# A change to a kernel

A Trainium2 kernel in Tile for eight cores. Each change is traced through the code before it is run; then its result is given, and at the end why.

## The inputs

From the reference program:

~~~python
D_MODEL = 1024
BATCH = 1
SEQ = 1024
DEPTH = 1
GLA_HEADS = 4
GLA_DK = 64
GLA_DV = 128
GLA_RANK = 16
GLA_TAU = 16.0
GLA_CHUNK = 16
DIFF_HEADS = 4
DIFF_DH = 64
DIFF_DV = 2 * DIFF_DH
Q_BLOCK = 128
ALIBI_MAX_BIAS = 8.0
D_FF = 2816
EPS = 1e-6
N_BRANCH = 2
N_MOD = 9
GLA_KW = GLA_HEADS * GLA_DK
GLA_VW = GLA_HEADS * GLA_DV
DIFF_QW = DIFF_HEADS * 2 * DIFF_DH
DIFF_VW = DIFF_HEADS * DIFF_DV
IN_SIZES = (GLA_KW, GLA_KW, GLA_VW, GLA_VW, GLA_RANK, DIFF_QW, DIFF_QW, DIFF_VW, N_BRANCH * D_MODEL)
IN_COLS = GLA_KW * 2 + GLA_VW * 2 + GLA_RANK + DIFF_QW * 2 + DIFF_VW + N_BRANCH * D_MODEL
kernel_name = "hybrid_gla_diffattn_macaron_adaln"
_drawn_inputs = setup_float32
def setup_float32(seed: int = 0) -> dict:
    key = jax.random.key(0)
    ks = jax.random.split(key, 24)
    L, D = DEPTH, D_MODEL
    nrm = jax.random.normal
    def gain(k, n):
        return 1.0 + 0.02 * nrm(k, (L, n), jnp.float32)
    return {
        "x": nrm(ks[0], (BATCH, SEQ, D), jnp.float32),
        "c": nrm(ks[1], (BATCH, D), jnp.float32),
        "w_ada": nrm(ks[2], (L, D, N_MOD * D), jnp.float32) * (0.5 * D ** -0.5),
        "b_ada": 0.02 * nrm(ks[3], (L, N_MOD * D), jnp.float32),
        "ffn1_norm": gain(ks[4], D),
        "ffn1_w_in": nrm(ks[5], (L, D, 2 * D_FF), jnp.float32) * D ** -0.5,
        "ffn1_w_out": nrm(ks[6], (L, D_FF, D), jnp.float32) * D_FF ** -0.5,
        "mix_norm": gain(ks[7], D),
        "w_in": nrm(ks[8], (L, D, IN_COLS), jnp.float32) * D ** -0.5,
        "gla_alpha_w2": nrm(ks[9], (L, GLA_RANK, GLA_KW), jnp.float32) * GLA_RANK ** -0.5,
        "gla_alpha_b": 0.1 * nrm(ks[10], (L, GLA_KW), jnp.float32),
        "gla_head_norm": gain(ks[11], GLA_DV),
        "diff_lq1": 0.1 * nrm(ks[12], (L, DIFF_DH), jnp.float32),
        "diff_lk1": 0.1 * nrm(ks[13], (L, DIFF_DH), jnp.float32),
        "diff_lq2": 0.1 * nrm(ks[14], (L, DIFF_DH), jnp.float32),
        "diff_lk2": 0.1 * nrm(ks[15], (L, DIFF_DH), jnp.float32),
        "diff_head_norm": gain(ks[16], DIFF_DV),
        "w_branch_a": nrm(ks[17], (L, GLA_VW, D), jnp.float32) * GLA_VW ** -0.5,
        "w_branch_b": nrm(ks[18], (L, DIFF_VW, D), jnp.float32) * DIFF_VW ** -0.5,
        "w_out": nrm(ks[19], (L, D, D), jnp.float32) * D ** -0.5,
        "ffn2_norm": gain(ks[20], D),
        "ffn2_w_in": nrm(ks[21], (L, D, 2 * D_FF), jnp.float32) * D ** -0.5,
        "ffn2_w_out": nrm(ks[22], (L, D_FF, D), jnp.float32) * D_FF ** -0.5,
        "final_norm": 1.0 + 0.02 * nrm(ks[23], (D,), jnp.float32),
    }
def setup_float32(seed=0):
    import zlib
    import numpy as np
    out = dict(_drawn_inputs(seed))
    spreads = {}
    factors = {'b_ada': 2.951,
     'ffn1_norm': 8.0,
     'mix_norm': 8.0,
     'gla_alpha_b': 8.0,
     'gla_head_norm': 23.342,
     'diff_lq1': 7.387,
     'diff_lk1': 3.125,
     'diff_lq2': 64.0,
     'diff_lk2': 6.233,
     'diff_head_norm': 64.0,
     'ffn2_norm': 30.442,
     'final_norm': 8.42}
    for name, (base, spread) in spreads.items():
        noise = np.random.default_rng([zlib.crc32(name.encode()), seed]).standard_normal(out[name].shape)
        drawn = base * np.exp(spread * noise) if base else spread * noise
        out[name] = __import__('jax').numpy.asarray(drawn.astype(out[name].dtype))
    for name, factor in factors.items():
        out[name] = (out[name] * factor).astype(out[name].dtype)
    return out
def setup_inputs():
    return {k: jnp.asarray(v).astype(jnp.bfloat16) for k, v in setup_float32(0).items()}
~~~

## The kernel

This version passes the check below. Parts that the changes do not touch are left out, as marked.

~~~python
import numpy as np
from concourse import mybir, bass
from concourse.libnrt import (
    TRN2_NUM_CORES_PER_NODE as NODE,
    PhysicalAddress,
    get_dma_mask_from_physical,
    logical_to_physical_core_id,
)
from concourse.kernels.custom_comms.operand import DstId, remote_transfer
BF = mybir.dt.bfloat16
HF = mybir.dt.float16
F32 = mybir.dt.float32
I16 = mybir.dt.int16
AF = mybir.ActivationFunctionType
OP = mybir.AluOpType
G = [list(range(8))]
SYNC = mybir.DependencyInfo(mybir.DependencyClass.Sync, mybir.DependencyReason.DATA)
EPS = 1e-6
# ... lines 19 to 34 left out
class Plan:
    def __init__(self, caps):
        self.caps, self.ops, self.users, self.tag = caps, [], {}, {}
    def op(self, fn, eng, deps=(), use=(), new=(), after=0):
# ... lines 39 to 43 left out
        o["names"] = [n for _, n in new]
        self.ops.append(o)
        return o
    def run(self):
        ops = self.ops
        succ = [[] for _ in ops]
# ... lines 50 to 66 left out
        def est(o, e):
# ... lines 68 to 70 left out
            for tag in set(o["new"]):
                need, busy = o["new"].count(tag), sorted(tokens(tag))
                spare = self.caps[tag] - need
                if len(busy) > spare:
                    t = max(t, busy[len(busy) - spare - 1] + 100)
            return t
        while todo:
# ... lines 78 to 89 left out
            t, fin, i, e = min((c for c in cand if c[2] == i), key=lambda c: (c[1], c[3]))
            o = ops[i]
            o["on"] = e
            start[i], end[i] = t, fin
            free[e] = fin
# ... lines 95 to 102 left out
def kernel(tc, ins, outs):
    nc = tc.nc
    V, S, P, T = nc.vector, nc.scalar, nc.gpsimd, nc.tensor
    pid = nc.sync.partition_id()
    z = nc.sync.snap(pid % 2)
    def put(cc, sem, dst_of, out_of, in_of, acquire):
        for arm in tc.SwitchCoreId([mybir.EngineType.Pool], n=4 * NODE):
# ... lines 110 to 116 left out
            if d is not None:
                pd, m = mask(rank, d)
                cc.remote_dma_fused(
                    [
                        remote_transfer(
# ... lines 122 to 125 left out
                            dst=out_of(rank),
# ... lines 127 to 132 left out
    class Link:
        def __init__(self, bufs):
            self.bufs = bufs
            self.ctx = tc.collective(replica_groups=G, shared_outs=[b for g in bufs for b in (g if isinstance(g, list) else [g])] + [dmy[:]], sems=len(bufs) + 1)
            self.cc = self.ctx.__enter__()
            self.passed = self.cc.remote_sem_update_broadcast(self.cc.sems[-1]).ins
        def cast(self, i, src, **how):
            cc = self.cc
            inc = cc.remote_dma_broadcast_einops(self.bufs[i], src, remote_sem=cc.sems[i], **how)
            cc.wait_inc(cc.sems[i], inc, acquire=[self.bufs[i]])
        def swap(self, i, src):
            cc = self.cc
            put(cc, cc.sems[i], lambda r: r ^ 1, lambda r: self.bufs[i], lambda r: src, [self.bufs[i]])
        def close(self):
            self.cc.wait_inc(self.cc.sems[-1], self.passed.remote_sem_inc(), acquire=[dmy[:]])
            self.ctx.__exit__(None, None, None)
        def to_root(self, i, slot, src):
            cc = self.cc
            put(cc, cc.sems[i], lambda r: 0 if r else None, slot, lambda r: src, self.bufs[i])
    with (
        tc.sbuf_pool(name="sb", bufs=1) as sb,
        tc.psum_pool(name="ps", bufs=1) as pp,
        tc.manual_schedule(),
    ):
        def big():
            return pp.tile([128, 2, 512], F32, name="big", tag="big", bufs=2)
        def sm(shape=(128, 512), dt=F32):
            return pp.tile(list(shape), dt, name="sm", tag="sm", bufs=4)
        def ring(shape):
            return sb.tile(list(shape), BF, name="w", tag="w", bufs=22)
        def s4(shape, dt=F32):
            return sb.tile(list(shape), dt, name="s4", tag="s4", bufs=4)
        def s2(shape, dt=BF):
            return sb.tile(list(shape), dt, name="s2", tag="s2", bufs=5)
        def st(n=8):
            return sb.tile([128, n], F32, name="st", tag="st", bufs=16)
# ... lines 169 to 176 left out
        S.dma_start(out=crow[:], in_=vec(ins["c"]))
        S.dma_start(out=rows1[0:8, :], in_=vec(ins["ffn1_norm"]))
        S.dma_start(out=rows1[8:24, :], in_=vec(ins["b_ada"], 0, 16))
        x2 = sb.tile([128, 2, 1024], BF, name="x2", tag="X4a")
        nc.sync.dma_start(out=x2[:, 0, :], in_=ins["x"][0, bass.ds(pid * 128, 128), :])
        adaA = sb.tile([128, 8, 256], BF, name="adaA", tag="X4c")
        adaA_dma = nc.sync.dma_start(out=adaA[:], in_=wada[0, :, bass.ds(pid * 256, 256)].rearrange("(k p) f -> p k f", p=128))
        nc.sync.dma_start(out=x2[:, 1, :], in_=ins["x"][0, bass.ds(nc.s_assert_within(pid * 128 + 128 - z * 256, 0, 896), 128), :])
# ... lines 185 to 197 left out
        def ffn_in_piece(W, c):
# ... lines 199 to 203 left out
            else:
                t = [ring((128, 8, 256))[:] for _ in range(2)]
# ... lines 206 to 233 left out
        nc.sync.dma_start(out=tab[:], in_=table[bass.ds(pid, 1), :].squeeze(0).partition_broadcast(128))
# ... lines 235 to 241 left out
        for i in range(4):
            n = 256 if i < 3 else 128
            t = ring((128, 8, n))
            ld(out=t[:], in_=wada[0, :, bass.ds(pid * 896 + (2048 + i * 256), n)].rearrange("(k p) f -> p k f", p=128))
            adaB.append(t)
        f1i += [ffn_in_piece(F1, c) for c in range(4, 6)]
        f1o = load_rows(ins["ffn1_w_out"], 11)
        ones = sb.tile([128, 128], BF, name="ones")
        mh = sb.tile([128, 8], F32, name="mh")
        epsc = sb.tile([128, 1], F32, name="epsc")
        V.memset(ones[:], 1.0)
        V.memset(mh[:], -0.5)
        V.memset(epsc[:], EPS)
        ident = sb.tile([128, 128], BF, name="ident")
        P.affine_select(out=ident[:], in_=ones[:], pattern=[[-1, 128]], compare_op=OP.is_equal, fill=0.0, base=0, channel_multiplier=1)
        identh = sb.tile([128, 128], HF, name="identh")
        V.tensor_copy(out=identh[:], in_=ident[:])
        cmask = sb.tile([128, 128], I16, name="cmask")
        ones16 = sb.tile([128, 128], I16, name="ones16")
        P.memset(ones16[:], 1)
        P.affine_select(out=cmask[:], in_=ones16[:], pattern=[[1, 128]], compare_op=OP.is_ge, fill=0.0, base=0, channel_multiplier=-1)
        def rstd(out, ssq, n, w):
            t = sb.tile([128, w], F32, name="rst%d" % w, tag="rst%d" % w, bufs=2)
            V.tensor_scalar(out=t[:], in0=ssq, scalar1=1.0 / n, scalar2=EPS, op0=OP.mult, op1=OP.add)
            P.tensor_tensor(out=out, in0=t[:], in1=mh[:, 0:w], op=OP.pow)
        def rstd_act(out, ssq, n):
            S.activation(out=out, in_=ssq, func=AF.Ln, scale=1.0 / n, bias=epsc[:])
            S.activation(out=out, in_=out, func=AF.Exp, scale=-0.5)
        pc = sm((128, 8), BF)
        T.transpose(pc[:, 0:8], crow[:], ident[0:8, 0:8])
        cact = sb.tile([128, 8], HF, name="cact")
        S.activation(out=cact[:], in_=pc[:, 0:8], func=AF.Silu)
        ssx = st(3)
        junk = s2((128, 1024))
        S.activation(out=junk[:], in_=x2[:, 0, :], func=AF.Square, accum_out=ssx[:, 0:1])
        pc1 = sm((128, 24), BF)
        T.transpose(pc1[:, 0:24], rows1[:], ident[0:24, 0:24])
        warm = sm((128, 128))
# ... lines 280 to 285 stand in the diff
        modc = sb.tile([128, 72], F32, name="modc")
        gA = sb.tile([128, 8, 2], F32, name="gA")
        gB = sb.tile([128, 8, 7], F32, name="gB")
        def ada(wt, nt, dst):
            pm = sm((128, 8))
            for t in range(nt):
                for k in range(8):
                    T.matmul(pm[:, t : t + 1], wt[t // 2][:, k, (t % 2) * 128 : (t % 2) * 128 + 128], cact[:, k : k + 1], start=(k == 0), stop=(k == 7))
            mine = sb.tile([128, nt], F32, name="mine%d" % nt)
            V.tensor_copy(out=mine[:], in_=pm[:, 0:nt])
            link.cast(0, mine[:], repeat="R p f -> S p R f")
        pm = sm((128, 8))
        for t in range(2):
            for k in range(8):
                T.matmul(pm[:, t : t + 1], adaA[:, k, t * 128 : t * 128 + 128], cact[:, k : k + 1], start=(k == 0), stop=(k == 7))
        warmup(16)
        mine = sb.tile([128, 2], F32, name="mine2")
        V.tensor_copy(out=mine[:], in_=pm[:, 0:2])
        junk = s2((128, 1024))
        V.scalar_tensor_tensor(out=junk[:, 0:512], in0=x2[:, 1, 0:512], scalar=1.0, in1=x2[:, 1, 0:512], op0=OP.mult, op1=OP.mult, accum_out=ssx[:, 1:2])
        junk = s2((128, 1024))
        S.activation(out=junk[:, 0:512], in_=x2[:, 1, 512:1024], func=AF.Square, accum_out=ssx[:, 2:3])
        V.tensor_tensor(out=ssx[:, 1:2], in0=ssx[:, 1:2], in1=ssx[:, 2:3], op=OP.add)
        rx = st(2)
        t2_ = st(2)
        V.tensor_scalar(out=t2_[:, 0:2], in0=ssx[:, 0:2], scalar1=1.0 / 1024, scalar2=EPS, op0=OP.mult, op1=OP.add)
        with tc.collective(replica_groups=G, shared_outs=[gA[:]], sems=1) as cc:
            inc = cc.remote_dma_broadcast_einops(gA[:], mine[:], remote_sem=cc.sems[0], repeat="R p f -> S p R f")
            P.tensor_tensor(out=rx[:, 0:2], in0=t2_[:, 0:2], in1=mh[:, 0:2], op=OP.pow)
            cc.wait_inc(cc.sems[0], inc, acquire=[gA[:]])
        dgx = sb.tile([128, 2, 128], HF, name="dgx")
        for o in range(2):
            V.tensor_scalar(out=dgx[:, o, :], in0=identh[:], scalar1=rx[:, o : o + 1], scalar2=None, op0=OP.mult)
        pu = [big(), big()]
        puv = [p[:].rearrange("p a (b o t) -> p (a b) o t", o=2, t=128) for p in pu]
        for d in range(8):
            for o in range(2):
                T.matmul(puv[d // 4][:, d % 4, o, :], x2[:, o, d * 128 : d * 128 + 128], dgx[:, o, :], start=True, stop=True)
        A1 = sb.tile([128, 8], F32, name="A1")
        V.tensor_tensor(out=modc[:, 0:16], in0=gA[:].rearrange("p a b -> p (a b)"), in1=cols1[:, 8:24], op=OP.add)
        V.scalar_tensor_tensor(out=A1[:], in0=modc[:, 8:16], scalar=1.0, in1=cols1[:, 0:8], op0=OP.add, op1=OP.mult)
        uT = sb.tile([128, 2, 8, 128], HF, name="uT", tag="uT")
        for d in range(8):
            src = puv[d // 4][:, d % 4, :, :]
            if d % 2 == 0:
                V.tensor_scalar(out=uT[:, :, d, :], in0=src, scalar1=A1[:, d : d + 1], scalar2=modc[:, d : d + 1], op0=OP.mult, op1=OP.add)
            else:
                S.activation(out=uT[:, :, d, :], in_=src, func=AF.Identity, scale=A1[:, d : d + 1], bias=modc[:, d : d + 1])
        recvb = [sb.tile([128, 4, 128], HF, name="recvb%d" % i) for i in range(2)]
        rcvA = [sb.tile([128, 8, 128], HF, name="rcvA%d" % i) for i in range(3)]
        kvg = sb.tile([128, 8, 130], F32, name="kvg", tag="X4c")
        rcvB = sb.tile([128, 8, 128], HF, name="rcvB")
        u3p = sb.tile([128, 1, 8, 128], BF, name="u3p")
        link = Link([gB[:], recvb[0][:], recvb[1][:], rcvA[0][:], rcvA[1][:], rcvA[2][:], kvg[:], rcvB[:], u3p[:, 0]])
        xT = sb.tile([128, 8, 128], BF, name="xT", tag="Y3")
        aT = sb.tile([128, 11, 256], HF, name="aT", tag="aT6")
# ... lines 342 to 344 left out
        P.iota(out=T8[:], pattern=[[1, 1024]], base=-768, channel_multiplier=-1, allow_small_or_imprecise_dtypes=True)
        P.tensor_scalar(out=T8[:], in0=T8[:], scalar1=tab[:, 10:11], scalar2=None, op0=OP.subtract)
        tm = s4((128, 1024))
        P.tensor_scalar(out=tm[:], in0=T8[:], scalar1=0.0, scalar2=-3e30, op0=OP.is_gt, op1=OP.mult)
        P.tensor_scalar(out=T8[:], in0=T8[:], scalar1=tab[:, 11:12], scalar2=None, op0=OP.mult)
        P.tensor_tensor(out=T8[:], in0=T8[:], in1=tm[:], op=OP.add)
# ... lines 351 to 353 left out
        ls = st(2)
        gz = sb.tile([128, 2], F32, name="gz")
        ggl = sb.tile([128, 1], F32, name="ggl")
        def misc(ft):
            if ft == 2:
                pt = sm((128, 8, 128), BF)
                for d in range(8):
                    T.transpose(pt[:, d, :], x2[:, 0, d * 128 : d * 128 + 128], ident[:])
                V.tensor_copy(out=xT[:], in_=pt[:])
            if ft == 4:
                pc2 = sm((128, 76), BF)
                T.transpose(pc2[:, 0:76], rows2[:], ident[0:76, 0:76])
# ... lines 366 to 368 left out
            if ft == 5:
# ... lines 370 to 374 left out
                V.tensor_reduce(out=ls[:, 0:2], in_=lp[:], axis=mybir.AxisListType.X, op=OP.add)
            if ft == 8:
                ada(adaB, 7, gB)
        def ffn_in_ft(uT, wi, dst, ft, toks, dt, scale):
            w = wi[(ft + 1) // 2]
            off = ((ft + 1) % 2) * 128 if ft else 0
            n = toks.stop - toks.start
            ps = sm((128, 2, n * 128))
            for gu in range(2):
                for k in range(8):
                    T.matmul(ps[:, gu, 0 : n * 128].rearrange("p (o t) -> p o t", o=n), w[gu][:, k, off : off + 128], uT[:, toks, k, :], start=(k == 0), stop=(k == 7))
            sg = sb.tile([128, n * 128], dt, name="sg", tag="sg", bufs=3)
            S.activation(out=sg[:], in_=ps[:, 0, 0 : n * 128], func=AF.Silu)
            a, b = sg[:], ps[:, 1, 0 : n * 128]
            if n == 1:
                a, b = [t.rearrange("p (b t) -> p b t", b=2) for t in (a, b)]
            V.scalar_tensor_tensor(out=dst, in0=a, scalar=scale, in1=b, op0=OP.mult, op1=OP.mult)
        for ft in range(11):
            ffn_in_ft(uT, f1i, aT[:, ft, :], ft, slice(0, 2), HF, 0.125)
            misc(ft)
        V.tensor_tensor(out=modc[:, 16:72], in0=gB[:].rearrange("p a b -> p (a b)"), in1=cols2[:, 16:72], op=OP.add)
        gt1 = sb.tile([128, 8], F32, name="gt1")
        gt2 = sb.tile([128, 8], F32, name="gt2")
        gt3 = sb.tile([128, 8], F32, name="gt3")
        A2 = sb.tile([128, 8], F32, name="A2")
        A3 = sb.tile([128, 8], F32, name="A3")
        V.tensor_scalar(out=gt1[:], in0=modc[:, 16:24], scalar1=4.0, scalar2=None, op0=OP.mult)
        V.tensor_scalar(out=gt2[:], in0=modc[:, 40:48], scalar1=0.5, scalar2=None, op0=OP.mult)
        V.tensor_scalar(out=gt3[:], in0=modc[:, 64:72], scalar1=0.5, scalar2=None, op0=OP.mult)
        V.scalar_tensor_tensor(out=A2[:], in0=modc[:, 32:40], scalar=1.0, in1=cols2[:, 0:8], op0=OP.add, op1=OP.mult)
        V.scalar_tensor_tensor(out=A3[:], in0=modc[:, 56:64], scalar=1.0, in1=cols2[:, 8:16], op0=OP.add, op1=OP.mult)
# ... lines 406 to 408 left out
        wdv = load_cols(WI, 2576, 512)
        wgqk = load_cols(WI, 0, 512)
        wga = sb.tile([128, 8, 16], BF, name="wga")
        nc.sync.dma_start(out=wga[:], in_=WI[0, :, 1536:1552].rearrange("(k p) f -> p k f", p=128))
        wgv = load_cols(WI, 512, 512)
        wgr = load_cols(WI, 1024, 512)
        wgt = [load_cols(WI, 3088 + i * 512, 512) for i in range(4)]
        sendb = [sb.tile([128, 4, 128], HF, name="sendb%d" % i, tag="sb%d" % i) for i in range(2)]
        h1T = sb.tile([128, 8, 128], F32, name="h1T")
        def out_T(c, wt, rhs, nk):
            ps = sm((128, 4, 128))
            for i in range(4):
                for k in range(nk):
                    T.matmul(ps[:, i, :], wt[k // 2][:, k % 2, (4 * c + i) * 128 : (4 * c + i) * 128 + 128], rhs(k), start=(k == 0), stop=(k == nk - 1))
            return ps
        for c in range(2):
            o = out_T(c, f1o, lambda k: aT[:, k, 128:256], 11)
            for i in range(4):
                S.activation(out=sendb[c][:, i, :], in_=o[:, i, :], func=AF.Copy, scale=gt1[:, 4 * c + i : 4 * c + i + 1])
        S.preload_act_table_set("natural_log_exp_and_others")
        S.activation(out=ls[:, 0:2], in_=ls[:, 0:2], func=AF.Exp)
        nlam = sb.tile([128, 1], F32, name="nlam")
        V.tensor_scalar(out=nlam[:], in0=ls[:, 1:2], scalar1=ls[:, 0:1], scalar2=LAM0, op0=OP.subtract, op1=OP.subtract)
        isc = sb.tile([128, 1], F32, name="isc")
        S.activation(out=isc[:], in_=nlam[:], func=AF.Abs)
        V.tensor_scalar(out=isc[:], in0=isc[:], scalar1=1.0, scalar2=None, op0=OP.add)
        lw = sb.tile([128, 2], F32, name="lw")
        V.reciprocal(out=lw[:, 0:1], in_=isc[:])
        V.tensor_tensor(out=lw[:, 1:2], in0=lw[:, 0:1], in1=nlam[:], op=OP.mult)
        for g in range(2):
            link.swap(1 + g, sendb[g][:])
# ... lines 440 to 467 stand in the diff
        X = {}
        def proj_pair(name, wt, deps=()):
            def f(e):
                X[name] = sm((128, 2, 128))
                for a in range(2):
                    for k in range(8):
                        T.matmul(X[name][:, a, :], wt[:, k, a * 128 : a * 128 + 128], u2[:, k, :], start=(k == 0), stop=(k == 7))
            return pl.op(f, {"PE": 1060}, deps, new=[("sm", name)])
        def proj_tok(name, wt):
            def f(e):
                X[name] = sm((128, 2, 128))
                for k in range(8):
                    T.matmul(X[name][:].rearrange("p a f -> p (a f)"), u2[:, k, :], wt[:, k, :], start=(k == 0), stop=(k == 7))
            return pl.op(f, {"PE": 1060}, (), new=[("sm", name)])
        def copy(out, in_, e, scale=None):
            if e == "ACT":
                if scale is None:
                    S.activation(out=out, in_=in_, func=AF.Copy)
                else:
                    S.activation(out=out, in_=in_, func=AF.Copy, scale=scale)
            elif scale is None:
                V.tensor_copy(out=out, in_=in_)
            else:
                V.tensor_scalar(out=out, in0=in_, scalar1=scale, scalar2=None, op0=OP.mult)
        srcA = [sb.tile([128, 8, 128], HF, name="srcA%d" % i, tag="srcA%d" % i) for i in range(3)]
        sv = [t[:].rearrange("p (h z) f -> p h z f", z=2) for t in srcA]
        net = []
        for i, w in enumerate((wdq, wdk, wdv)):
            ev = []
            for c in range(2):
# ... lines 498 to 508 left out
        gq = sb.tile([128, 2, 128], HF, name="gq")
        gk = sb.tile([128, 2, 128], HF, name="gk")
# ... lines 511 to 514 left out
        def f(e):
            X["ga"] = sm((16, 128))
            for k in range(8):
                T.matmul(X["ga"][:, 0:128], wga[:, k, :], u2[:, k, :], start=(k == 0), stop=(k == 7))
        m = pl.op(f, {"PE": 550}, (), new=[("sm", "ga")])
        gaT = sb.tile([16, 128], F32, name="gaT")
        m = pl.op(lambda e: copy(gaT[:], X["ga"][:, 0:128], e), {"ACT": 200, "DVE": 200}, [m], use=["ga"])
        def f(e):
            X["la"] = sm((128, 2, 128))
            for a in range(2):
                T.matmul(X["la"][:, a, :], w2[:, a * 128 : a * 128 + 128], gaT[:], start=True, stop=True)
        m = pl.op(f, {"PE": 500}, [m], new=[("sm", "la")])
        lx = sb.tile([128, 2, 128], F32, name="lx", tag="k1", bufs=4)
        la = sb.tile([128, 2, 128], F32, name="la", tag="k1", bufs=4)
        lmin = sb.tile([128, 2, 128], F32, name="lmin", tag="k1", bufs=4)
        lb = sb.tile([128, 2, 128], F32, name="lb")
        def f(e):
            for a in range(2):
                V.tensor_scalar(out=lx[:, a, :], in0=X["la"][:, a, :], scalar1=cols2[:, 72 + a : 73 + a], scalar2=None, op0=OP.add)
# ... lines 534 to 536 left out
        m1 = pl.op(lambda e: S.activation(out=la[:], in_=la[:], func=AF.Exp, scale=-1.0), {"ACT": 310}, [m1])
# ... lines 538 to 542 left out
        def f(e):
            for a in range(2):
                V.tensor_tensor_scan(out=lb[:, a, :], data0=lmin[:, a, :], data1=la[:, a, :], initial=0.0, op0=OP.add, op1=OP.subtract)
# ... lines 546 to 548 left out
        gv = sb.tile([128, 4, 128], HF, name="gv")
# ... lines 550 to 554 left out
        def f(e):
            X["ek"] = sb.tile([128, 2, 128], F32, name="ek", tag="k1", bufs=4)
            for a in range(2):
                S.activation(out=X["ek"][:, a, :], in_=lb[:, a, :], func=AF.Exp, scale=-1.0 / 16, bias=bl16[:, a : a + 1])
        m = pl.op(f, {"ACT": 590}, [o_lb])
        kh = sb.tile([128, 2, 128], HF, name="kh")
        m = pl.op(lambda e: V.tensor_tensor(out=kh[:], in0=X["ek"][:], in1=gk[:], op=OP.mult), {"DVE": 340}, [m, o_gk])
        def f(e):
            X["pkt"] = sm((128, 2, 128), HF)
            for a in range(2):
                T.transpose(X["pkt"][:, a, :], kh[:, a, :], identh[:])
        m = pl.op(f, {"PE": 140}, [m], new=[("sm", "pkt")])
        khT = sb.tile([128, 2, 128], HF, name="khT")
        m = pl.op(lambda e: copy(khT[:], X["pkt"][:, 0:2, :], e), {"ACT": 270, "DVE": 200}, [m], use=["pkt"])
        def f(e):
            X["pkv"] = sm((128, 2, 128))
            for h in range(4):
                a, hh = h // 2, h % 2
                T.matmul(X["pkv"][hh * 64 : hh * 64 + 64, a, :], khT[:, a, hh * 64 : hh * 64 + 64], gv[:, h, :], start=True, stop=True)
        m = pl.op(f, {"PE": 270}, [m] + o_gv, new=[("sm", "pkv")])
# ... lines 575 to 581 left out
        dks = [sb.tile([128, 8, 128], F32, name="dk_", tag="dk", bufs=2) for _ in range(2)]
        o_kt = []
        for a in range(2):
            def f(e, a=a):
                P.tensor_tensor(
# ... lines 587 to 592 left out
            m = pl.op(lambda e, a=a: S.activation(out=dks[a][:], in_=dks[a][:], func=AF.Exp, scale=1.0 / 16), {"ACT": 950}, [m])
# ... lines 594 to 601 left out
        def f(e):
            X["dq"] = sb.tile([128, 16, 16], F32, name="dq_", tag="k1", bufs=4)
            V.tensor_tensor(out=X["dq"][:], in0=lbs, in1=mid[:].unsqueeze(2).to_broadcast([128, 16, 16]), op=OP.subtract)
        m = pl.op(f, {"DVE": 340}, [o_lb])
        m = pl.op(lambda e: S.activation(out=X["dq"][:], in_=X["dq"][:], func=AF.Exp, scale=1.0 / 16), {"ACT": 310}, [m])
# ... lines 607 to 613 left out
        def f(e):
            X["eq"] = sb.tile([128, 2, 128], F32, name="eq", tag="k1", bufs=4)
            S.activation(out=X["eq"][:], in_=lb[:], func=AF.Exp, scale=1.0 / 16)
# ... lines 617 to 619 left out
        def f(e):
            X["psc"] = big()
            for h in range(4):
                a, hh = h // 2, h % 2
                r0 = hh * 64
                for i in range(8):
                    T.matmul(
# ... lines 627 to 632 left out
        m = pl.op(f, {"PE": 1300}, o_kt + [o_qt], new=[("big", "psc")])
        scm = sb.tile([128, 2, 2, 128], BF, name="scm")
        P.memset(scm[:], 0.0)
# ... lines 636 to 644 left out
        def f(e):
            t8, t8b = [st(8), st(8)], [st(8), st(8)]
            for a in range(2):
                V.tensor_tensor_scan(out=cum[:, a, :], data0=kvg[:, :, 128 + a], data1=zz[:], initial=0.0, op0=OP.add, op1=OP.add)
            for a in range(2):
                V.scalar_tensor_tensor(out=t8[a][:], in0=kvg[:, :, 128 + a], scalar=1.0, in1=tab[:, 0:8], op0=OP.mult, op1=OP.mult, accum_out=pre[:, a : a + 1])
            for a in range(2):
                V.tensor_scalar(out=t8b[a][:], in0=cum[:, a, :], scalar1=-1.0, scalar2=pre[:, a : a + 1], op0=OP.mult, op1=OP.add)
            for a in range(2):
                V.tensor_tensor(out=t8b[a][:], in0=t8b[a][:], in1=tab[:, 0:8], op=OP.mult)
            for a in range(2):
                V.tensor_tensor(out=wst[:, a, :], in0=t8b[a][:], in1=nm[:], op=OP.add)
        m = pl.op(f, {"DVE": 1200}, [o_kvg])
        m = pl.op(lambda e: S.activation(out=wst[:], in_=wst[:], func=AF.Exp, scale=1.0 / 16), {"ACT": 110}, [m])
        qw = sb.tile([128, 2, 7, 128], BF, name="qw", tag="uT")
        o_qw = []
        for a in range(2):
            def f(e, a=a):
                eng = V if e == "DVE" else P
# ... lines 664 to 670 left out
        def f(e):
            X["pog"] = big()
            for h in range(4):
                a, hh = h // 2, h % 2
                o = X["pog"][:, hh, a * 128 : a * 128 + 128]
                T.matmul(o, scm[:, hh, a, :], gv[:, h, :], start=True, stop=False)
                for r in range(7):
                    T.matmul(
# ... lines 679 to 684 left out
        m = pl.op(f, {"PE": 2100}, o_qw + [o_scm], new=[("big", "pog")])
        ssg = st(4)
        ogv = lambda h: X["pog"][:, h % 2, (h // 2) * 128 : (h // 2) * 128 + 128]
        def f(e):
            for h in range(4):
                junk = sb.tile([128, 128], BF, name="junk", tag="junk", bufs=2)
                S.activation(out=junk[:], in_=ogv(h), func=AF.Square, accum_out=ssg[:, h : h + 1])
# ... lines 692 to 694 left out
        m = pl.op(lambda e: V.tensor_scalar(out=rgt[:], in0=ssg[:, 0:4], scalar1=1.0 / 128, scalar2=EPS, op0=OP.mult, op1=OP.add), {"DVE": 70}, [m])
        m = pl.op(lambda e: P.tensor_tensor(out=rg[:], in0=rgt[:], in1=mh[:, 0:4], op=OP.pow), {"POOL": 950}, [m])
        ogn = sb.tile([128, 4, 128], HF, name="ogn", tag="ogn")
# ... lines 698 to 701 left out
        def f(e):
            X["pyt"] = sm((128, 4, 128), HF)
            for h in range(4):
                T.transpose(X["pyt"][:, h, :], ogn[:, h, :], identh[:])
        o_pyt = pl.op(f, {"PE": 270}, [m], new=[("sm", "pyt")])
        gth = sb.tile([128, 4, 128], HF, name="gth", tag="gth")
        o_gs = []
        for c in range(2):
            n = "gr%d" % c
            m = proj_pair(n, wgr[c])
            m = pl.op(lambda e, c=c, n=n: S.activation(out=gth[:, 2 * c : 2 * c + 2, :], in_=X[n][:], func=AF.Tanh, scale=0.5), {"ACT": 310}, [m, settab], use=[n])
            o_gs.append(
                pl.op(
                    lambda e, c=c, n=n: V.scalar_tensor_tensor(
                        out=gth[:, 2 * c : 2 * c + 2, :], in0=gth[:, 2 * c : 2 * c + 2, :], scalar=1.0, in1=X[n][:], op0=OP.add, op1=OP.mult
# ... lines 717 to 726 left out
        gtT = sb.tile([128, 16, 128], HF, name="gtT")
        o_gt = []
        for i in range(8):
            n = "gt%d" % i
            m = proj_pair(n, wgt[i // 2][i % 2])
            o_gt.append(
                pl.op(lambda e, i=i, n=n: S.activation(out=gtT[:, 2 * i : 2 * i + 2, :], in_=X[n][:], func=AF.Tanh, scale=0.5), {"ACT": 310}, [m, settab], use=[n])
            )
        qs = sb.tile([128, 4, 128], HF, name="qs")
        qv = rcvA[0][:].rearrange("p (j z) f -> p j z f", z=2)
        def f(e):
            V.tensor_scalar(out=qs[:], in0=qv[:, :, 0, :], scalar1=tab[:, 8:9], scalar2=None, op0=OP.mult)
            V.scalar_tensor_tensor(out=qs[:], in0=qv[:, :, 1, :], scalar=tab[:, 9:10], in1=qs[:], op0=OP.mult, op1=OP.add)
        o_qs = pl.op(f, {"DVE": 1050}, [net[0]])
        o_B = []
        for j in (3, 2, 1, 0):
# ... lines 743 to 746 left out
            def f(e, a=a, nb=nb, j=j):
                a["s"] = [big(), big()]
                for c in range(0, nb, 4):
                    for i in range(2):
                        w = min(4, nb - c)
                        T.matmul(
# ... lines 753 to 758 left out
            sc = pl.op(f, {"PE": 140 * nb // 2}, [o_qs, net[1]], new=[("big", "s%d0" % j), ("big", "s%d1" % j)])
            ex = []
            for i in range(2):
                def f(e, a=a, n=n, i=i, mst=mst, j=j):
                    a["sp%d" % i] = s4((128, 1024))
                    V.tensor_tensor_reduce(
# ... lines 765 to 767 left out
                        scale=0.125,
                        scalar=-3e38,
                        op0=OP.add,
# ... lines 771 to 774 left out
                m = pl.op(f, {"DVE": 270 + 133 * nb}, [sc], use=["s%d%d" % (j, i)], new=[("s4", "sp%d%d" % (j, i))])
                def f(e, a=a, n=n, i=i, mst=mst, lst=lst):
                    a["p%d" % i] = s2((128, 1024))
                    S.activation(out=a["p%d" % i][:, 0:n], in_=a["sp%d" % i][:, 0:n], func=AF.Exp, bias=mst[:, i : i + 1], accum_out=lst[:, i : i + 1])
                ex.append(pl.op(f, {"ACT": 280 + 107 * nb}, [m], use=["sp%d%d" % (j, i)], new=[("s2", "p%d%d" % (j, i))]))
            def f(e, a=a, lst=lst, rl=rl):
                V.reciprocal(out=rl[:], in_=lst[:])
                V.tensor_tensor(out=rl[:], in0=rl[:], in1=lw[:], op=OP.mult)
                a["dg"] = sb.tile([128, 2, 128], HF, name="dga", tag="dga", bufs=2)
                for i in range(2):
                    V.tensor_scalar(out=a["dg"][:, i, :], in0=identh[:], scalar1=rl[:, i : i + 1], scalar2=None, op0=OP.mult)
            dg = pl.op(f, {"DVE": 600}, ex)
            ats = []
            for c in range(0, nb, 4):
                w = min(4, nb - c)
                pn = "pat%d%d" % (j, c)
                def f(e, a=a, c=c, w=w, pn=pn):
                    X[pn] = sm((128, 4, 128))
                    for b in range(w):
                        for i in range(2):
                            T.matmul(X[pn][:, b, :], a["p%d" % i][:, (c + b) * 128 : (c + b) * 128 + 128], a["dg"][:, i, :], start=(i == 0), stop=(i == 1))
                m = pl.op(f, {"PE": 133 * w}, [dg], use=["p%d0" % j, "p%d1" % j], new=[("sm", pn)])
                def f(e, a=a, c=c, w=w, pn=pn):
                    if c == 0:
                        a["at"] = s2((128, 8, 128))
                    copy(a["at"][:, c : c + w, :], X[pn][:, 0:w, :], e)
                ats.append(pl.op(f, {"ACT": 50 + 107 * w, "DVE": 70 + 133 * w}, [m] + ats, use=[pn] + (["at%d" % j] if c else []), new=[] if c else [("s2", "at%d" % j)]))
            def f(e, a=a, nb=nb, j=j):
                X["o%d" % j] = sm((128, 128))
                for b in range(nb):
                    T.matmul(X["o%d" % j][:, 0:128], a["at"][:, b, :], rcvA[2][:, b, :], start=(b == 0), stop=(b == nb - 1))
            m = pl.op(f, {"PE": 67 * nb}, ats + [net[2]], use=["at%d" % j], new=[("sm", "o%d" % j)])
            sj, rj = sb.tile([128, 1], F32, name="sj%d" % j), sb.tile([128, 1], F32, name="rj%d" % j)
            def f(e, j=j, sj=sj):
                junk = sb.tile([128, 128], BF, name="junk", tag="junk", bufs=2)
                S.activation(out=junk[:], in_=X["o%d" % j][:, 0:128], func=AF.Square, scale=isc[:], accum_out=sj[:])
            m = pl.op(f, {"ACT": 350}, [m], use=["o%d" % j])
            m = pl.op(lambda e, sj=sj: V.tensor_scalar(out=sj[:], in0=sj[:], scalar1=1.0 / 128, scalar2=EPS, op0=OP.mult, op1=OP.add), {"DVE": 70}, [m])
            m = pl.op(lambda e, sj=sj, rj=rj: P.tensor_tensor(out=rj[:], in0=sj[:], in1=mh[:, 0:1], op=OP.pow), {"POOL": 510}, [m])
            def f(e, j=j, rj=rj, a=a):
                a["on"] = sb.tile([128, 128], HF, name="on", tag="on", bufs=2)
                V.tensor_scalar(out=a["on"][:], in0=X["o%d" % j][:, 0:128], scalar1=rj[:], scalar2=isc[:], op0=OP.mult, op1=OP.mult)
            m = pl.op(f, {"DVE": 320}, [m], use=["o%d" % j])
            def f(e, j=j, a=a):
                X["t%d" % j] = sm((128, 128), HF)
                T.transpose(X["t%d" % j][:, 0:128], a["on"][:], identh[:])
            m = pl.op(f, {"PE": 70}, [m], new=[("sm", "t%d" % j)])
            def f(e, j=j):
                if "srcB" not in X:
                    X["srcB"] = sb.tile([128, 8, 128], HF, name="srcB", tag="srcA0")
# ... lines 825 to 832 left out
        ybT = sb.tile([128, 4, 128], HF, name="ybT", tag="sb1")
        rv = rcvB[:].rearrange("p (h z) f -> p h z f", z=2)
        W = {}
# ... lines 836 to 840 left out
        o_yb = pl.op(lambda e: V.tensor_tensor(out=ybT[:], in0=rv[:, :, 0, :], in1=rv[:, :, 1, :], op=OP.add), {"DVE": 340}, [netB])
        o_t1 = []
        for br, yT, dep, tt in (("a", yaT, o_ya, "1"), ("b", ybT, o_yb, "2")):
            for c in range(2):
                n = "br%s%d" % (br, c)
                def f(e, br=br, yT=yT, c=c, n=n):
                    X[n] = sm((128, 4, 128))
                    for d in range(4):
                        dd = 4 * c + d
                        for h in range(4):
                            T.matmul(X[n][:, d, :], W[br][h // 2][:, h % 2, dd * 128 : dd * 128 + 128], yT[:, h, :], start=(h == 0), stop=(h == 3))
                m = pl.op(f, {"PE": 1060}, [dep, o_ld], new=[("sm", n)])
                g = 4 * c + (8 if br == "b" else 0)
                def f(e, tt=tt, c=c, g=g, n=n):
                    if tt not in X:
                        X[tt] = sb.tile([128, 8, 128], BF, name="tt" + tt, tag="srcA" + tt)
                    V.scalar_tensor_tensor(out=X[tt][:, 4 * c : 4 * c + 4, :], in0=gtT[:, g : g + 4, :], scalar=1.0, in1=X[n][:], op0=OP.add, op1=OP.mult)
                m = pl.op(
                    f,
                    {"DVE": 610},
                    [m] + net + o_gt[g // 2 : g // 2 + 2],
                    use=[n],
                )
                if br == "a":
                    o_t1.append(m)
                else:
                    def f(e, c=c):
                        if "mix" not in X:
                            X["mix"] = sb.tile([128, 8, 128], BF, name="mixT", tag="dk", bufs=2)
                        sl = slice(4 * c, 4 * c + 4)
                        V.tensor_tensor(out=X["mix"][:, sl, :], in0=X["1"][:, sl, :], in1=X["2"][:, sl, :], op=OP.add)
                    pl.op(f, {"DVE": 340}, [m, o_t1[c]])
        pl.run()
        mixT = X["mix"]
        wo = W["o"]
        f2i = [ffn_in_piece(ins["ffn2_w_in"], c) for c in range(6)]
        f2o = load_rows(ins["ffn2_w_out"], 11)
        fnb = sb.tile([128, 1024], BF, name="fnb")
        nc.sync.dma_start(out=fnb[:], in_=ins["final_norm"][:].partition_broadcast(128))
        S.preload_act_table_set("natural_log_exp_and_others")
# ... lines 881 to 893 stand in the diff
        link.swap(8, uT3[:, 0])
        link.close()
# ... lines 896 to 916 stand in the diff
                ffn_in_ft((uT3, u3p)[o], f2i, aT2[:, ft, :, o, :], ft, slice(0, 1), BF, 1.0)
                if o == 0:
                    misc2(ft)
        og = [[ring((128, 2, 1024)) for _ in range(2)] for _ in range(2)]
        for b in range(2):
            P.memset(og[b][0][:, 1:2, :], 0.0)
            P.memset(og[b][0][64:128, 0:1, :], 0.0)
            P.memset(og[b][1][:], 0.0)
        send2 = [sb.tile([128, 1024], BF, name="send2%d" % b, tag="Y1" if b else "Y3") for b in range(2)]
        recv2 = [[sb.tile([64, 512], BF, name="recv2%d%d" % (b, n), tag=("srcA1", "srcA2", "gth", "ogn")[2 * b + n]) for n in range(2)] for b in range(2)]
        h2m = sb.tile([64, 2, 1024], BF, name="h2m", tag="X4c")
        for b in range(2):
# ... lines 929 to 977 stand in the diff
~~~

## The check

Each version is built for the chip and then run in the instruction-level simulator with its race detector on. The run must end, and the outputs must be finite and agree with the reference within bounds. A version can fail by a data race, a semaphore race, a deadlock, NaN or inf, wrong values, a read of memory that it has not written, or a refusal by the build. The simulator fills memory that was never written with NaN and refuses most reads of bytes that still belong to an earlier tile. Tile gives a tile its slot at its first write; tiles of one tag take their slots in the order in which the code first writes them, while other ready work may be reordered; a deadlock over slots is found when the kernel is built. The race detector takes semaphore waits and drains, with what follows from them, as order. Queue order serves between TensorE's matmuls and transposes, except in the row-tile case below; on another engine it does not order a compute instruction's write after an earlier compute instruction's read, whatever the distance. It also counts as data races, when nothing orders them, two engines on one PSUM bank and 32-partition quadrant, reads included; two matmuls from different row tiles of one tiling mode into one bank and quadrant; and two Pool instructions in which different Q7 cores both read or both write the same 16 partitions, the cores being counted from each operand's start partition. A wait on an engine's compute instruction covers its earlier compute instructions. Most reads of SBUF or PSUM bytes last written under another tensor's name are refused, padding included.

## Change 1, to the kernel above

~~~diff
--- before.py
+++ after.py
@@ -280,6 +280,10 @@
         def warmup(n):
             for _ in range(n):
                 T.matmul(warm[:, 0:128], ones[:], ones[:], start=True, stop=True)
+        def busy(n):
+            t = big()
+            for _ in range(n):
+                T.matmul(t[:, 0, 0:128], ones[:], ones[:], start=True, stop=True)
         warmup(24)
         cols1 = sb.tile([128, 24], F32, name="cols1")
         V.tensor_copy(out=cols1[:], in_=pc1[:, 0:24])
@@ -440,28 +444,33 @@
         def normed(hT, pssq, A, B, dst):
             r = sb.tile([128, 128], F32, name="rT", tag="rT", bufs=2)
             rstd_act(r[:], pssq[:, 0:128], 1024)
-            hA = s4((128, 8, 128))
-            for i in range(8):
-                V.tensor_scalar(out=hA[:, i, :], in0=hT[:, i, :], scalar1=A[:, i : i + 1], scalar2=None, op0=OP.mult)
             tmp = s4((128, 8, 128))
             for i in range(8):
-                V.tensor_tensor(out=tmp[:, i, :], in0=hA[:, i, :], in1=r[:], op=OP.mult)
-                if i in (4, 6, 7):
-                    V.tensor_scalar(out=dst(i), in0=tmp[:, i, :], scalar1=B[:, i : i + 1], scalar2=None, op0=OP.add)
+                V.scalar_tensor_tensor(out=tmp[:, i, :], in0=hT[:, i, :], scalar=A[:, i : i + 1], in1=r[:], op0=OP.mult, op1=OP.mult)
+                if i in (2, 4, 6):
+                    P.tensor_scalar(out=dst(i), in0=tmp[:, i, :], scalar1=B[:, i : i + 1], scalar2=None, op0=OP.add)
                 else:
                     S.activation(out=dst(i), in_=tmp[:, i, :], func=AF.Identity, bias=B[:, i : i + 1])
-        for i in range(8):
-            if i % 4 == 0:
-                po = out_T(i // 4, f1o, lambda k: aT[:, k, 0:128], 11)
-            V.scalar_tensor_tensor(out=h1T[:, i, :], in0=po[:, i % 4, :], scalar=gt1[:, i : i + 1], in1=xT[:, i, :], op0=OP.mult, op1=OP.add)
         sq = s2((128, 8, 128))
         pssq = sm((128, 128))
+        def resid(wt, rhs, nk, gate, res, dst):
+            for c in range(4):
+                ps = sm((128, 2, 128))
+                for i in range(2):
+                    for k in range(nk):
+                        T.matmul(ps[:, i, :], wt[k // 2][:, k % 2, (2 * c + i) * 128 : (2 * c + i) * 128 + 128], rhs(k), start=(k == 0), stop=(k == nk - 1))
+                if c == 3:
+                    busy(12)
+                for i in range(2 * c, 2 * c + 2):
+                    V.scalar_tensor_tensor(out=dst[:, i, :], in0=ps[:, i % 2, :], scalar=gate[:, i : i + 1], in1=res[:, i, :], op0=OP.mult, op1=OP.add)
+                    S.activation(out=sq[:, i, :], in_=dst[:, i, :], func=AF.Square)
+            for i in range(8):
+                T.matmul(pssq[:, 0:128], ones[:], sq[:, i, :], start=(i == 0), stop=(i == 7))
+            busy(24)
+        xr = s4((128, 8, 128))
         for g in range(2):
-            gs_ = slice(4 * g, 4 * g + 4)
-            V.tensor_tensor(out=h1T[:, gs_, :], in0=h1T[:, gs_, :], in1=recvb[g][:], op=OP.add)
-            S.activation(out=sq[:, gs_, :], in_=h1T[:, gs_, :], func=AF.Square)
-            for i in range(4 * g, 4 * g + 4):
-                T.matmul(pssq[:, 0:128], ones[:], sq[:, i, :], start=(i == 0), stop=(i == 7))
+            P.tensor_tensor(out=xr[:, 4 * g : 4 * g + 4, :], in0=xT[:, 4 * g : 4 * g + 4, :], in1=recvb[g][:], op=OP.add)
+        resid(f1o, lambda k: aT[:, k, 0:128], 11, gt1, xr, h1T)
         u2 = sb.tile([128, 8, 128], HF, name="u2", tag="Y1")
         normed(h1T, pssq, A2, modc[:, 24:32], lambda i: u2[:, i, :])
         pl = Plan({"sm": 4, "big": 2, "s4": 4, "s2": 5})
@@ -881,13 +890,7 @@
         h2T = sb.tile([128, 8, 128], F32, name="h2T", tag="X4b")
         sq = s2((128, 8, 128))
         pssq = sm((128, 128))
-        for i in range(8):
-            if i % 4 == 0:
-                pw = out_T(i // 4, wo, lambda k: mixT[:, k, :], 8)
-            V.scalar_tensor_tensor(out=h2T[:, i, :], in0=pw[:, i % 4, :], scalar=gt2[:, i : i + 1], in1=h1T[:, i, :], op0=OP.mult, op1=OP.add)
-            S.activation(out=sq[:, i, :], in_=h2T[:, i, :], func=AF.Square)
-        for i in range(8):
-            T.matmul(pssq[:, 0:128], ones[:], sq[:, i, :], start=(i == 0), stop=(i == 7))
+        resid(wo, lambda k: mixT[:, k, :], 8, gt2, h1T, h2T)
         uT3 = sb.tile([128, 1, 8, 128], BF, name="uT3", tag="uT")
         normed(h2T, pssq, A3, modc[:, 48:56], lambda i: uT3[:, 0, i, :])
         S.preload_act_table_set("silu_and_others")
@@ -896,21 +899,24 @@
         h2b = s2((128, 8, 128))
         h2t = sb.tile([128, 1024], BF, name="h2t", tag="Y4")
         g3b = sb.tile([128, 1024], F32, name="g3b", tag="dk", bufs=2)
+        dgs = [sb.tile([128, 128], HF, name="dg%d" % d, tag="dg%d" % d) for d in range(4)]
+        S.activation(out=h2b[:], in_=h2T[:], func=AF.Copy)
         def misc2(ft):
-            if ft == 1:
-                V.tensor_copy(out=h2b[:], in_=h2T[:])
+            if ft == 4:
                 ph = sm((128, 8, 128), BF)
                 for d in range(8):
                     T.transpose(ph[:, d, :], h2b[:, d, :], ident[:])
-                V.tensor_copy(out=h2t[:], in_=ph[:].rearrange("p a b -> p (a b)"))
-            if ft in (3, 4):
-                n = ft - 3
+                S.activation(out=h2t[:], in_=ph[:].rearrange("p a b -> p (a b)"), func=AF.Copy)
+            if ft in (5, 7):
+                n = (ft - 5) // 2
+                for d in range(4):
+                    V.tensor_scalar(out=dgs[d][:], in0=identh[:], scalar1=gt3[:, n * 4 + d : n * 4 + d + 1], scalar2=None, op0=OP.mult)
+            if ft in (6, 8):
+                n = (ft - 6) // 2
                 pg = sm((128, 512))
                 for d in range(4):
-                    dg = sb.tile([128, 128], HF, name="dg", tag="dg", bufs=2)
-                    V.tensor_scalar(out=dg[:], in0=identh[:], scalar1=gt3[:, n * 4 + d : n * 4 + d + 1], scalar2=None, op0=OP.mult)
-                    T.matmul(pg[:, d * 128 : d * 128 + 128], ones[:], dg[:], start=True, stop=True)
-                V.tensor_copy(out=g3b[:, n * 512 : n * 512 + 512], in_=pg[:])
+                    T.matmul(pg[:, d * 128 : d * 128 + 128], ones[:], dgs[d][:], start=True, stop=True)
+                S.activation(out=g3b[:, n * 512 : n * 512 + 512], in_=pg[:], func=AF.Copy)
         aT2 = sb.tile([128, 11, 2, 2, 64], BF, name="aT2", tag="aT6")
         for o in range(2):
             for ft in range(11):
@@ -929,49 +935,60 @@
             nc.sync.dma_start(out=h2m[:, b, :], in_=h2t[b * 64 : b * 64 + 64, :])
         O = outs[0][0].rearrange("(t s q b p) f -> b t q p s f", t=2, s=2, q=2, b=2)
         f3s = [sb.tile([64, 1024], F32, name="f3%d" % b, tag="s4", bufs=4) for b in range(2)]
+        fgs = [sb.tile([64, 1024], F32, name="fg%d" % b, tag="s4", bufs=4) for b in range(2)]
+        def cols(n):
+            return slice(n * 512, n * 512 + 512)
         def mm2(b, n):
-            sl = slice(n * 512, n * 512 + 512)
+            sl = cols(n)
             po = sm((128, 512))
             for ft in range(11):
                 T.matmul(po[:], aT2[:, ft, b, :, :], f2o[ft // 2][:, ft % 2, sl], start=(ft == 0), stop=(ft == 10))
             V.tensor_tensor(out=send2[b][64:128, sl], in0=po[64:128, :], in1=g3b[64:128, sl], op=OP.mult)
             V.tensor_tensor(out=f3s[b][:, sl], in0=po[0:64, :], in1=g3b[0:64, sl], op=OP.mult)
             V.tensor_tensor(out=f3s[b][:, sl], in0=f3s[b][:, sl], in1=h2m[:, b, sl], op=OP.add)
+            tail.swap(2 * b + n, send2[b][64:128, sl])
         ss2 = [st(2) for _ in range(2)]
-        def half(b, n):
-            sl = slice(n * 512, n * 512 + 512)
+        rst = [st(2) for _ in range(2)]
+        def half(b, n, E):
+            sl = cols(n)
             V.tensor_tensor(out=f3s[b][:, sl], in0=f3s[b][:, sl], in1=recv2[b][n][:], op=OP.add)
             junk = s2((128, 1024))
             S.activation(out=junk[0:64, 0:512], in_=f3s[b][:, sl], func=AF.Square, accum_out=ss2[b][0:64, n : n + 1])
-        def fin(b):
-            f3, ss = f3s[b], ss2[b]
-            V.tensor_tensor(out=ss[0:64, 0:1], in0=ss[0:64, 0:1], in1=ss[0:64, 1:2], op=OP.add)
-            ro = st(1)
-            t = st(1)
-            V.tensor_scalar(out=t[0:64, 0:1], in0=ss[0:64, 0:1], scalar1=1.0 / 1024, scalar2=EPS, op0=OP.mult, op1=OP.add)
-            P.tensor_tensor(out=ro[0:64, 0:1], in0=t[0:64, 0:1], in1=mh[0:64, 0:1], op=OP.pow)
-            yo = s2((128, 1024))[0:64, :]
-            V.scalar_tensor_tensor(out=yo, in0=f3[:], scalar=ro[0:64, 0:1], in1=fnb[0:64, :], op0=OP.mult, op1=OP.mult)
-            tail.to_root(4 + b, lambda r: og[b][r // 4][(r % 2) * 64 : (r % 2) * 64 + 64, (r // 2) % 2, :], yo)
-            nc.sync.dma_start(out=O[b, 0, 0][:, 0], in_=yo)
-            for t in range(2):
-                for q in range(2):
-                    s0 = 0 if t or q else 1
-                    nc.sync.dma_start(out=O[b, t, q][:, s0:2], in_=og[b][t][q * 64 : q * 64 + 64, s0:2, :])
-        def swap2(b):
+            E.tensor_tensor(out=fgs[b][:, sl], in0=f3s[b][:, sl], in1=fnb[0:64, sl], op=OP.mult)
+            if n == 0:
+                V.tensor_scalar(out=rst[b][0:64, 0:1], in0=ss2[b][0:64, 0:1], scalar1=1.0 / 1024, scalar2=EPS, op0=OP.mult, op1=OP.add)
+            else:
+                V.scalar_tensor_tensor(out=rst[b][0:64, 0:1], in0=ss2[b][0:64, 1:2], scalar=1.0 / 1024, in1=rst[b][0:64, 0:1], op0=OP.mult, op1=OP.add)
+                P.tensor_tensor(out=rst[b][0:64, 1:2], in0=rst[b][0:64, 0:1], in1=mh[0:64, 0:1], op=OP.pow)
+        yos = [None, None]
+        def scaled(b):
+            yos[b] = s2((128, 1024))[0:64, :]
             for n in range(2):
-                tail.swap(2 * b + n, send2[b][64:128, n * 512 : n * 512 + 512])
+                if b == 0 or n == 0:
+                    S.activation(out=yos[b][:, cols(n)], in_=fgs[b][:, cols(n)], func=AF.Copy, scale=rst[b][0:64, 1:2])
+                else:
+                    V.tensor_scalar(out=yos[b][:, cols(n)], in0=fgs[b][:, cols(n)], scalar1=rst[b][0:64, 1:2], scalar2=None, op0=OP.mult)
+        def send(b):
+            tail.to_root(4 + b, lambda r: og[b][r // 4][(r % 2) * 64 : (r % 2) * 64 + 64, (r // 2) % 2, :], yos[b])
+        def store(b):
+            with tc.If(pid == 0):
+                nc.sync.dma_start(out=O[b, 0, 0][:, 0], in_=yos[b])
+                for t in range(2):
+                    for q in range(2):
+                        s0 = 0 if t or q else 1
+                        nc.sync.dma_start(out=O[b, t, q][:, s0:2], in_=og[b][t][q * 64 : q * 64 + 64, s0:2, :])
         tail = Link([recv2[b][n][:] for b in range(2) for n in range(2)] + [[t[:] for t in og[b]] for b in range(2)])
         mm2(0, 0)
         mm2(0, 1)
-        swap2(0)
+        half(0, 0, V)
         mm2(1, 0)
-        half(0, 0)
-        half(0, 1)
-        fin(0)
+        half(0, 1, P)
+        scaled(0)
+        half(1, 0, V)
         mm2(1, 1)
-        swap2(1)
-        half(1, 0)
-        half(1, 1)
-        fin(1)
-        tail.close()
+        send(0)
+        store(0)
+        half(1, 1, V)
+        scaled(1)
+        send(1)
+        store(1)
~~~

### Trace

1. Inventory in diff order.
 - `busy(n)`: writes a `big` PSUM tile that nothing reads.
 - `normed`: `hA` is dropped, one fused V op writes `tmp` (tag s4), and Pool takes i = 2, 4, 6.
 - `resid`: four `sm` tiles, `sq`, `pssq`, two `busy` calls; `xr` (s4) is formed on Pool.
 - The h2 stage now calls `resid`.
 - `misc2`: `dgs` with tags dg0 to dg3, evacuations on ACT, different ft steps.
 - Tail: `fgs` (s4), `rst` (st), `yos` (s2), swap inside `mm2`, stores under `tc.If(pid == 0)`, and `tail.close()` removed.

2. `busy`. Does it collide in PSUM? A `big` tile is 128 x 2 x 512 fp32, two banks; two slots take four banks and the four `sm` slots the other four. In `resid`, `busy(12)` takes one slot and `busy(24)` the next. Before the first call `pu` has been evacuated into `uT`; before the second the plan has finished with its own `big` tiles. Only TensorE touches the tile, so there is no second engine on its banks. The next tenant, for instance `psc`, is first written by TensorE too. Nothing here collides.

3. `resid`, slots by hand. First writes come in the order ps0, ps1, ps2, ps3, `pssq`, although `pssq = sm(...)` stands earlier. With four slots, `pssq` needs ps0 to be free, which needs V's reads for i = 0, 1. Those need only ps0, `gate` and `res`. The squares i = 0..7 need `dst`, and the `pssq` matmuls need the squares. No edge runs back. For c = 3 the columns are (2*3 + i)*128, that is 768 and 896, the end of 1024. `ps[:, i % 2, :]` gives i = 6 → 0 and 7 → 1, as written.

4. Accumulation in one bank: the i = 0 group closes before i = 1 starts. The Trainium skill's PSUM page says a first matmul clears bits and not data, so the finished columns stay. V's reads come after both groups in the code. The closure names `sq` and `pssq` are rebound before the second call, so the second call uses the new tiles.

5. `xr`. Who writes its bytes? Pool writes groups g = 0, 1, four feature blocks each, all eight before V reads. `recvb[g]` is acquired through `link.swap(1 + g, ...)`. Algebra: gate*po + (xT + recvb) equals the old sum; the sender already scaled `sendb` by `gt1`. Both operands are SBUF, legal on Pool.

6. `normed`. `(hT * A) * r`, then + B, is unchanged. S takes i = 0, 1, 3, 5, 7 and Pool 2, 4, 6, so all eight slices are written. Pool's operands all start at partition 0, so each Q7 core keeps its own 16 partitions. `A`, `B` are [128,1] fp32 columns. Closed.

7. `misc2`. `h2b` is written by ACT before the loop and transposed at ft 4. `dgs` is written at ft 5 (n = 0), read at 6, rewritten at 7 (n = 1), read at 8. The rewrite after read is across V and TensorE on one named tile, and Tile supplies that wait. `g3b` columns 0..511 come at ft 6 and 512..1023 at ft 8, both before `mm2`. Growth is four tiles of 256 B against two, 512 B per partition; the total cannot be formed from the printed lines.

8. Tail slots. s4 first writes: `f3s[0]` in mm2(0,0), `fgs[0]` in half(0,0), `f3s[1]` in mm2(1,0), `fgs[1]` in half(1,0): four tiles, four slots, with `tmp` already consumed. s2 first writes: junk00, junk01, yos0, junk10, junk11, yos1; the sixth takes junk00's slot, which only ACT wrote. No cycle.

9. Tail arithmetic. `rst` column 0 is ss0/1024 + EPS, then adds ss1/1024; Pool's pow writes column 1. Then `fgs` = f3 * fnb is scaled by it. This is the same norm. V and P each cover full 512-column halves; `E = P` in half(0,1) uses SBUF operands from partition 0.

10. Swap order. Pool meets swap 0, 1, 2, 3 and then to_root 4 and 5 on every core, with indices 2b + n into the first four buffers. Could a pair block on each other? Both partners send i before waiting for i, as far as the printed part of `put` shows; its waits are partly left out. No cross order appears.

11. Stores. Is `og` read before arrival? `to_root` passes `self.bufs[i]` as the acquire, and the stores follow in the code. Only core 0 stores now. The others skip `yos` and `og`, and the root holds the gathered result. `pid` is a Sync value and the block holds only Sync DMAs; whether `tc.If` accepts it from the other queues is not printed.

12. The removed last line. `Link.__init__` still executes `self.ctx.__enter__()` and `self.passed = self.cc.remote_sem_update_broadcast(self.cc.sems[-1]).ins`. For `tail` there are six buffers, hence seven semaphores, and sems[6] receives the broadcasts of the group. The only wait on it is in `close`: `wait_inc(self.cc.sems[-1], self.passed.remote_sem_inc(), acquire=[dmy[:]])`, followed by `self.ctx.__exit__`. Is there another caller? `link.close()` closes the earlier object; `tail` is named only in swap, to_root and its creation. The last printed statement is `store(1)`. So increments from other cores reach sems[6] with no wait in this core ordering them before the kernel's end, `dmy` is never acquired, and the collective stays entered.

13. Could the other waits stand in? The swaps order only rank r with r ^ 1, and to_root orders senders with core 0. Core 2 never waits for anything core 5 sent, so core 5's increment on core 2's sems[6] has no ordering at all. A drain on core 2 covers its own work, not core 5's signal.

14. Weighing. The arithmetic, slots, PSUM and Pool accesses hold. The unclosed `tail` leaves remote increments unordered on every schedule. A builder check on an open collective would come earlier, but no printed line shows one. The forecast is a semaphore race on the tail's last semaphore, with build refusal as the alternative.

Verdict before the run: it fails with a semaphore race (chance of passing: 27 in 100).

### Result

The version failed with a semaphore race.

~~~text
concourse.bass_interp.WorkerRaceCondition: Worker process crashed during simulation: 7 (exit code 1), 8 (exit code 1)
Worker 7 raised bass_rust.SemaphoreRace: Pool (I-19372) clears semaphore 108:collective_7_88 from 32 to 0 but is not ordered after these increments of it, which may then land after it:
core 4 (I-5699) (incremented it to 18)
core 0 (I-5699) (incremented it to 20)
core 7 (I-5699) (incremented it to 22)
core 3 (I-5699) (incremented it to 24)
core 6 (I-5699) (incremented it to 26)
core 2 (I-5699) (incremented it to 28)
core 5 (I-5699) (incremented it to 30)
core 1 (I-5699) (incremented it to 32)
(The other workers' errors are in this exception's `raised`, and on stderr.)
~~~

## Trying a fix

Step 12 found this. The eight +2 increments by I-5699, 18 to 32, match `passed` on `tail.cc.sems[-1]`, likely semaphore 108; Pool's clear I-19372 follows unordered. The earlier 16 are likely `link`'s, already awaited. The repair must announce `tail`'s count: only `tail.close()` does.

~~~diff
--- before.py
+++ after.py
@@ -993,2 +993,3 @@
         send(1)
         store(1)
+        tail.close()
~~~

`tail.close()` announces the count of `passed` on the last semaphore and exits the collective. Every announced count is waited for at the end of the kernel, so the eight increments precede Pool's clear. `link` is already closed. The call adds no tile and no slot. What remains is a fault that this one hid, most likely around the stores under `tc.If(pid == 0)` or the new Pool work; the simulation had already reached the clear, which makes that less likely. Chance of passing: 86 in 100.

The patched version passed the check.

The pass confirms that `tail` needed its closing call, and the patch cures the fault: `tail.close()` restores the count's announcement and the exit from the collective. It was not run on a chip. It takes back only the removal of that line: the merged swaps, the new tail order and the stores under `tc.If(pid == 0)` all stay. That the earlier 16 counts came from `link` is not shown by the run. No other printed `Link` lacks its close.

## Why change 1 failed

The deciding rule is settled from the tools' source: as this kernel calls it, `wait_inc` declares a gain and holds no engine by itself, and the end of the kernel waits for every count declared so. It does not wait for an undeclared one, and here nothing else does. Before the change, the last line `tail.close()` made that declaration for the count that the constructor's broadcast brings. What a chip would do with an increment that lands after the clear is not shown.

The trace in hindsight. The forecast was right. Step 12 decided it: the `wait_inc` on `self.cc.sems[-1]` stands only in `close`, which no printed line calls for `tail`. Its words "`dmy` is never acquired" hold for `tail` only, since `link.close()` acquires `dmy` for the earlier object.

Step 13 is false in "Core 2 never waits for anything core 5 sent": the earlier `link.cast(0, ...)` announces pushes from all eight cores and acquires `gB`, and its readers precede the tail. Those waits do not order the tail's later signals. Step 13 also says "A drain on core 2 covers its own work"; the message lists all eight cores, so the clearing core's own increment is among the unordered ones.

Step 10 rested on the left-out part of `put`, and step 11 left `tc.If` open. The patched version keeps both, so its pass settles them for this check. The alternative of a build refusal in step 14 did not occur.

To carry over. When a change removes the closing call of a collective wrapper, check whether its constructor still broadcasts a semaphore whose count only that call announces with `wait_inc`.
